# A change to a kernel

A Trainium2 kernel in raw Bass. Each change is traced through the code before it is run; then its result is given, and at the end why.

## The inputs

From the reference program:

~~~python
D_MODEL = 1024
BATCH = 1
SEQ = 512
DEPTH = 1
MEM_TOKENS = 256
N_MEM_HEADS = 4
DH_MEM = 128
MEM_WIDTH = N_MEM_HEADS * DH_MEM
N_DIFF_HEADS = 8
DH_DIFF = 64
DIFF_Q_WIDTH = N_DIFF_HEADS * 2 * DH_DIFF
DIFF_V_WIDTH = N_DIFF_HEADS * 2 * DH_DIFF
Q_BLOCK = 128
POOL_WINDOWS = (2, 4, 8, 16)
POOL_GROUPS = len(POOL_WINDOWS)
POOL_GROUP_WIDTH = 128
POOL_WIDTH = POOL_GROUPS * POOL_GROUP_WIDTH
N_BRANCHES = 3
IN_COLS = 2 * DIFF_Q_WIDTH + DIFF_V_WIDTH + POOL_WIDTH + MEM_WIDTH + N_BRANCHES * D_MODEL
D_FF = 2816
CONV_WIDTH = 3
NORM_EPS = 1e-6
DEPTH_2 = 2
GRID_W = 64
CTX_LEN = 256
HEAD_DIM = 64
ROPE_THETA = 10000.0
EPS = 1e-6
NEG_INF = -1e30
ATTN_SCALE = HEAD_DIM ** -0.5
A_HEADS = 8
A_KV_HEADS = 2
B_HEADS = 8
B_KV_HEADS = 2
B_WINDOW = 128
C_WIDTH = 512
C_CONV = 31
D_HEADS = 8
NA_KH = 8
NA_KW = 16
A_Q = A_HEADS * HEAD_DIM
A_KV = A_KV_HEADS * HEAD_DIM
B_Q = B_HEADS * HEAD_DIM
B_KV = B_KV_HEADS * HEAD_DIM
D_W = D_HEADS * HEAD_DIM
EVEN_IN = sum(EVEN_WIDTHS)
def setup_inputs(seed=0):
    out = dict(first_inputs(seed))
    for name, value in second_inputs(seed + 1).items():
        if name != "x":
            out[name + "_2"] = value
    return out
def setup_inputs(seed=0):
    import zlib
    import numpy as np
    out = dict(_drawn_inputs(seed))
    spreads = {}
    factors = {'lambda_k1': 3.181,
     'lambda_q2': 3.335,
     'norm_mem': 8.0,
     'conv_b': 3.311,
     'ctx_2': 5.928,
     'mod_b_2': 8.0,
     'norm_g_2': 8.0,
     'a_q_gain_2': 8.0,
     'a_k_gain_2': 8.0,
     'b_sink_2': 8.0,
     'c_dw_b_2': 42.828,
     'c_ln_g_2': 22.424,
     'c_ln_b_2': 57.481,
     'd_rpb_2': 8.0}
    for name, (base, spread) in spreads.items():
        noise = np.random.default_rng([zlib.crc32(name.encode()), seed]).standard_normal(out[name].shape)
        drawn = base * np.exp(spread * noise) if base else spread * noise
        out[name] = __import__('jax').numpy.asarray(drawn.astype(out[name].dtype))
    for name, factor in factors.items():
        out[name] = (out[name] * factor).astype(out[name].dtype)
    return out
~~~

## The kernel

This version passes the check below. Parts that the changes do not touch are left out, as marked.

~~~python
import math
from contextlib import contextmanager
import numpy as np
import concourse.bass as bass
from concourse import mybir
from concourse.alu_op_type import AluOpType as ALU
F32 = mybir.dt.float32
F32R = mybir.dt.float32r
ACT = mybir.ActivationFunctionType
AX = mybir.AxisListType.X
P = 128
EPS = 1e-6
D_MODEL, SEQ, MEM, CTX = 1024, 512, 256, 256
DT = D_MODEL // P
# ... lines 15 to 28 left out
MOD_COLS = 256
PLACES = 4
CHUNK = DT * P
ROWS = dict(norm_mix_pre=8, norm_mem=8, norm_mix_post=8, norm_ffn_pre=8, norm_ffn_post=8, pool_scale=4,
            subln_g=1, final_g_2=8, norm_g_2=16, mod_b_2=48, conv_b=44, c_2=8, c_ctx_2=8,
            a_q_gain_2=1, a_k_gain_2=1, c_dw_b_2=4, c_ln_g_2=4, c_ln_b_2=4, conv_w=132, c_dw_w_2=124)
def row_places():
    at, places = 0, {}
    for name, n in ROWS.items():
        places[name] = at
        at += n
    return places, -(-at // P)
def shape_tables():
# ... lines 42 to 80 left out
    for g, w in enumerate(POOL_WINDOWS):
# ... lines 82 to 84 left out
class Signal:
    def __init__(self, nc, name, events):
        self.name, self.events = name, list(events)
        self.sem = nc.alloc_semaphore(name)
        self.at = {e: n + 1 for n, e in enumerate(self.events)}
        self.n = 0
        assert len(self.at) == len(self.events), name
    def __call__(self, *event):
        return self.sem, self.at[event if len(event) > 1 else event[0]]
# ... lines 94 to 97 left out
        return self.sem, 1
ONE = lambda n: [1] * n
GATED_POOL = [1, 1, 2] * 4
JOBS = [("up_", ONE(4)), ("q", ONE(8)), ("k", ONE(8)), ("v", [0, 4] * 4), ("pg", GATED_POOL), ("qm", ONE(4)), ("km", ONE(4)),
        ("vm", [0, 2] * 2), ("agt", ONE(16)), ("mg", GATED_POOL), ("wo", ONE(8)), ("up", ONE(44)), ("dn", ONE(24)),
        ("qA", ONE(4)), ("qB", ONE(4)), ("kvA", ONE(2)), ("kvB", ONE(2)), ("ag", ONE(4)), ("bg", ONE(4)), ("wo2", ONE(8)),
        ("u0", ONE(4)), ("u1", ONE(4)), ("dq", ONE(4)), ("dk", ONE(4)), ("dv", [0, 6] * 2), ("dg", ONE(4)), ("cg", ONE(4)),
        ("wo3", ONE(8))]
BY_ACT = dict(up_="-A-A", q="A" * 8, k="A" * 8, v="A" * 16, pg="AA--" * 4, qm="-A-A", km="-A-A", vm="-A-A", agt="AA--" * 4,
              mg="AA--" * 4, wo="A" * 8, dn="A" * 8, qA="AAAA", qB="AAAA", u0="--AA", u1="--AA", dq="AAAA", dk="AAAA",
              dv="A" * 12)
BY_DVE = dict(up_="D-D-", pg="--DD" * 4, qm="D-D-", km="D-D-", vm="D-D-", agt="--DD" * 4, mg="--DD" * 4, qA="DDDD",
# ... lines 110 to 115 stand in the diff
    return [(job, u) for job, pattern in table.items() for u, c in enumerate(pattern) if c != "-"]
def build(nc, a):
    PE, ACTE, DVE, POOL, SP = nc.tensor, nc.scalar, nc.vector, nc.gpsimd, nc.sync
    base = [(nc.sbuf_base + 63) // 64 * 64]
    def sb(name, shape, dt=F32):
        size = 4 * int(np.prod(shape[1:]))
        at = base[0]
        base[0] += (size + 63) // 64 * 64
        return nc.alloc_sbuf_tensor_at(name, shape, dt, offset=at)
    raw = sb("w_raw", [P, PLACES, CHUNK])
    whi, wlo = sb("w_hi", [P, PLACES, CHUNK], F32R), sb("w_lo", [P, PLACES, CHUNK], F32R)
    X0 = base[0]
# ... lines 128 to 134 left out
    ones = sb("ones", [P, P])
# ... lines 136 to 143 left out
    def region(at):
        pos = [at]
# ... lines 146 to 153 left out
    ps = nc.alloc_psum_tensor("ps", [P, 8 * 512], F32)
    def bank(b, n=512, off=0, parts=P):
        return ps[0:parts, b * 512 + off:b * 512 + off + n]
    def col(name, i=0):
        c = places[name] + i
        return cols[:, c:c + 1]
# ... lines 160 to 180 left out
    vt = put("v_tok", [P, NB, D_MODEL])
    bhi, blo = put("b_hi", [P, 4, SEQ], F32R), put("b_lo", [P, 4, SEQ], F32R)
    assert put.end == G0
    xin = region(R0 + 16384)("x_in", [P, NB, D_MODEL])
# ... lines 185 to 191 left out
    xin2 = region(F0)("x_again", [P, NB, D_MODEL])
# ... lines 193 to 205 left out
    mod_sums = [region(H0)("mod_sums0", [P, 2, MOD_COLS]),
                nc.alloc_sbuf_tensor_at("mod_sums1", [P, 2, MOD_COLS], F32, offset=C0 - 2048)]
    min_ = region(H0 + 2048)("mem_in", [P, CB, D_MODEL])
    om = region(H0 + 2048)("om", [P, NB, MEM_HEADS * P])
    put = region(C0)
    xjunk = [put(f"x_squares{n}", [P, D_MODEL]) for n in range(4)]
    mod_raw = [nc.alloc_sbuf_tensor_at(f"mod_raw{p}", [P, DT * MOD_COLS], F32, offset=C0 + p * 8192) for p in range(2)]
# ... lines 213 to 226 left out
    cin = nc.alloc_sbuf_tensor_at("ctx_in", [P, CB, D_MODEL], F32, offset=C0 - 16384)
# ... lines 228 to 257 left out
    ghi, glo = put("g_hi", [P, DT, ALL], F32R), put("g_lo", [P, DT, ALL], F32R)
# ... lines 259 to 291 left out
    tok = region(O0)("out_tok", [P, NB, D_MODEL])
# ... lines 293 to 295 left out
    for n, at in WORK_AT.items():
        put, width = region(at), CTX if n in ("c0", "c1") else SEQ
# ... lines 298 to 300 left out
    SUM_AT = dict(mix=G0, down=C0 - 16384 + 4 * CB * D_MODEL, layer=rest - 24576, final=R0)
    acc, asq = {}, {}
    for n, at in SUM_AT.items():
        put = region(at)
# ... lines 305 to 310 left out
    wdiag["hx1"], wdiag["final"] = acc["layer"], acc["final"]
# ... lines 312 to 315 left out
    first_chunk, n_chunks, chunk_last, round_after, n_tiles = {}, 0, [], {}, {}
    for job, ends in JOBS:
        first_chunk[job], u = n_chunks, 0
        for c, n in enumerate(ends):
# ... lines 320 to 351 left out
    tile_done = signal("tile_done", [e for job, _ in JOBS for e in each(job, n_tiles[job])])
# ... lines 353 to 367 left out
    squared = signal("squared", [e for n in ("h2", "hx0", "c0", "layer", "c1", "final") for e in each(n, DT)])
    summed = signal("summed", [(n, t) for n in ("mix", "down", "c0", "layer", "c1", "final")
                               for t in range(n in ("c0", "c1"), DT)])
    cleared = signal("cleared", ["mix", "down", "layer", "final"])
# ... lines 372 to 403 left out
    mods = [(layer, m) for layer in range(2) for m in range(MOD_CHUNKS)]
    weighed = signal("weighed", mods)
    product = signal("product", mods)
    mod_set = signal("mod_set", mods)
# ... lines 408 to 441 left out
    gated = [e for job in ("ag", "bg", "dg") for e in each(job, 4)]
# ... lines 443 to 445 left out
    g_lo = signal("g_lo", gated + each("cg", 4))
# ... lines 447 to 466 left out
    def in_ring(name, tiles, emptied, banks=(0, 1, 2, 3)):
        for u in range(tiles):
            b = banks[u % len(banks)]
            BANK[name, u], BEFORE[name, u] = b, holder.get(b)
            EMPTIED[name, u] = emptied(u)
            holder[b] = (name, u)
    def by_table(name):
        return lambda u: [s(name, u) for s in (freed_act, freed_dve) if (name, u) in s.at]
    for name in ("up_", "q", "k", "v"):
        in_ring(name, n_tiles[name], by_table(name))
    TWO = (0, 1)
    in_ring("pool", 4, lambda u: [pool_lo(u)], TWO)
    in_ring("pg", 16, by_table("pg"), TWO)
    in_ring("qm", 4, by_table("qm"), TWO)
    in_ring("mem", 8, lambda u: [n_lo("mem", u)], TWO)
    in_ring("km", 4, by_table("km"), TWO)
    in_ring("vm", 4, by_table("vm"), TWO)
    in_ring("ao", 8, lambda u: [ts_lo("ao", u)], (2, 3))
    in_ring("agt", 16, by_table("agt"), TWO)
    in_ring("om", 4, lambda u: [ts_lo("om", u)], (2, 3))
    in_ring("mg", 16, by_table("mg"), TWO)
    in_ring("wo", 8, by_table("wo"))
    in_ring("x", 8, lambda u: [x_added("mix", u)], (4, 5, 0, 1, 2, 3))
    in_ring("up", 44, lambda u: [ffn_tap(u)])
    in_ring("dn", 8, by_table("dn"))
    in_ring("c", 8, lambda u: [fm_act("c", u)])
    in_ring("qA", 4, by_table("qA"))
# ... lines 494 to 500 stand in the diff
        return BANK[name, u]
    def wait_bank(name, u):
        if BEFORE[name, u]:
            for s in EMPTIED[BEFORE[name, u]]:
                PE.wait_ge(*s)
    def act_step(ins):
        ins.then_inc(act_chain, 1)
        chained["act"] += 1
    def act_after():
        ACTE.wait_ge(act_chain, chained["act"])
    def dve_step(ins):
        ins.then_inc(dve_chain, 1)
# ... lines 513 to 521 left out
    D = D_MODEL
    def at_cols(w, start, end, width=P, r0=0, r1=D_MODEL):
        return [(w[r0:r1, c:c + width], (r1 - r0) // P, width) for c in range(start, end, width)]
    FF = D_FF
    SOURCES = dict(
# ... lines 527 to 536 left out
        dn=[c for t in range(8) for k in range(3)
            for c in at_cols(a["w_down"][0], P * t, P * t + P, P, 8 * k * P, min(8 * k + 8, FT) * P)],
        qA=at_cols(ev, 0, 512), qB=at_cols(ev, 1280, 1792), kvA=at_cols(ev, 512, 768), kvB=at_cols(ev, 1792, 2048),
        ag=at_cols(ev, 768, 1280), bg=at_cols(ev, 2048, 2560), wo2=at_cols(a["ev_w_out_2"][0], 0, 1024),
        u0=at_cols(od, 0, 256) + at_cols(od, 512, 768), u1=at_cols(od, 256, 512) + at_cols(od, 768, 1024),
        dq=at_cols(od, 1536, 2048), dk=at_cols(od, 2048, 2560), dv=at_cols(od, 2560, 3072), dg=at_cols(od, 3072, 3584),
        cg=at_cols(od, 1024, 1536), wo3=at_cols(a["od_w_out_2"][0], 0, 1024))
    CHUNKS = [c for job, _ in JOBS for c in SOURCES[job]]
    assert len(CHUNKS) == n_chunks
    def sp_chunk(c):
        src, kt, n = CHUNKS[c]
        if c >= PLACES:
            SP.wait_ge(*chunk_lo(c - PLACES))
        SP.dma_start(raw[:, c % PLACES, 0:kt * n].rearrange("p (k n) -> p k n", k=kt),
                     src.rearrange("(k p) n -> p k n", p=P)).then_inc(chunk_landed[c % PLACES], 16)
    def sp_mod(layer, m):
        if m == 0 and layer == 0:
# ... lines 554 to 559 stand in the diff
        SP.dma_start(mod_raw[m % 2][:].rearrange("p (k n) -> p k n", k=DT),
                     src.rearrange("(k p) n -> p k n", p=P)).then_inc(mod_landed[m % 2], 16)
    def act_round(c):
        if c >= n_chunks:
            return
        p, n = c % PLACES, CHUNKS[c][1] * CHUNKS[c][2]
        ACTE.wait_ge(chunk_landed[p], 16 * (c // PLACES + 1))
        if c >= PLACES:
            ACTE.wait_ge(*tile_done(*chunk_last[c - PLACES]))
        ACTE.activation(whi[:, p, 0:n], raw[:, p, 0:n], ACT.Copy).then_inc(*chunk_hi.by(c))
    def pool_windows():
        steps = [0]
# ... lines 572 to 580 left out
        for g, w in enumerate(POOL_WINDOWS):
            cur, sh, n = upT[:, g, :], 1, 0
            while sh < w:
                nxt = (s1, s2)[n % 2]
                POOL.wait_ge(pool_step, steps[0])
                step(POOL.tensor_tensor(nxt[:, POOL_PAD:], cur[:, POOL_PAD:], cur[:, POOL_PAD - sh:POOL_PAD + SEQ - sh],
                                        ALU.add))
# ... lines 588 to 599 left out
    def gpsimd_program():
        means = pool_windows()
        for c in range(n_chunks):
# ... lines 603 to 605 left out
            if c >= first_chunk["q"] + 4:
                next(means, None)
# ... lines 608 to 613 left out
    def mm3(out, whi_, wlo_, xhi_, xlo_, first, last, flip=False):
        for n, (w, x) in enumerate(((wlo_, xhi_), (whi_, xlo_), (whi_, xhi_))):
# ... lines 616 to 618 left out
    def pe_tile(job, u, xs, hi, lo, kt, ready=None):
        b = ring_bank(job, u)
        wait_bank(job, u)
        for n, (xh, xl, tok_) in enumerate(xs):
            for k in range(kt):
                if ready:
                    ready(n, k)
# ... lines 626 to 628 left out
        ins.then_inc(*tile_done.by(job, u))
        yield
    def pe_gemm(job, xs, ready=None, after_tile=None):
        for u in range(len(SOURCES[job])):
            c = first_chunk[job] + u
            PE.wait_ge(*chunk_lo(c))
            hi, lo = chunk_views(c)
            for _ in pe_tile(job, u, xs, hi, lo, DT, ready if u == 0 else None):
                yield
            if after_tile:
                after_tile(u)
    def pe_gated_branch(job, bx, kt, before_branch, ready):
        for j in range(4):
            c = first_chunk[job] + len(SOURCES[job]) // 4 * j
# ... lines 643 to 649 left out
            for i in range(2):
# ... lines 651 to 653 left out
                for _ in pe_tile(job, 4 * j + 2 + i, bx, hi, lo, kt, ready if j == i == 0 else None):
                    yield
    def pe_gemm_tokens(job, lhs, after_pair=None):
        for p in range(len(SOURCES[job]) // 2):
            c = first_chunk[job] + 2 * p
            PE.wait_ge(*chunk_lo(c + 1))
            hi, lo = pair_views(c)
            for n, (xh, xl, blk) in enumerate(lhs):
# ... lines 662 to 667 left out
                ins.then_inc(*tile_done.by(job, u))
# ... lines 669 to 689 left out
    def weave(main, side, n_main, n_side):
        done = 0
        for i in range(n_main):
            next(main)
            while (done + 1) * n_main <= (i + 1) * n_side:
                next(side)
                done += 1
        assert done == n_side
        assert next(main, None) is None and next(side, None) is None
    def act_copy(job, u, dst, src, scale=1.0):
        ACTE.wait_ge(*tile_done(job, u))
        ACTE.activation(dst, src, ACT.Copy, scale=scale).then_inc(*freed_act.by(job, u))
    def dve_copy(job, u, dst, src, scale=None):
        DVE.wait_ge(*tile_done(job, u))
# ... lines 704 to 707 left out
    def run(steps):
        for _ in steps:
            pass
# ... lines 711 to 716 left out
    T_COPIED = dict(qm=(qmT, SEQ, 0, P ** -0.5), up_=(upT, SEQ, POOL_PAD, None), km=(kmT, MEM, 0, None))
    def act_copied(job):
        dst, n, at, scale = T_COPIED[job]
        def evict(u):
            if u % 2:
                act_copy(job, u, dst[:, u, at:at + n], bank(ring_bank(job, u), n), 1.0 if scale is None else scale)
        return act_take(job, evict, always if n == SEQ else lambda u: False)
    def dve_copied(job):
        dst, n, at, scale = T_COPIED[job]
        def evict(u):
            if u % 2 == 0:
                dve_copy(job, u, dst[:, u, at:at + n], bank(ring_bank(job, u), n), scale)
# ... lines 729 to 775 left out
    def act_squares(name, src, ready):
        ACTE.preload_act_table(ACT.Sqrt)
        for t in range(DT):
            ready(t)
# ... lines 780 to 782 left out
    def pe_sum_squares(name):
        for t in range(DT):
            PE.wait_ge(*squared(name, t))
            for b in range(NB):
                ins = PE.matmul(bank(7, 1, b), wsq[name][t % 2][:, b * P:(b + 1) * P], ones[:, 0:1],
# ... lines 788 to 795 left out
    def dve_squares_summed(name):
        for t in range(1, DT):
# ... lines 798 to 800 left out
            DVE.tensor_tensor(wdiag[name][:], wdiag[name][:], wsq[name][t % 2][:],
                              ALU.add).then_inc(*summed.by(name, t))
    def pe_sum_of_sum(name, sum_, last):
        PE.wait_ge(*last)
        nb = tokens(name) // P
        for b in range(nb):
            ins = PE.matmul(bank(7, 1, b), sum_[:, b * P:(b + 1) * P], ones[:, 0:1], start=b == 0, stop=True,
                            skip_group_check=True)
        ins.then_inc(*sqsum.by(name, DT - 1))
    def act_rms(name, preload=True):
# ... lines 811 to 814 left out
        ACTE.activation(statistics(name)[0][:, 0:nb], bank(7, nb), ACT.Sqrt, scale=1.0 / D_MODEL,
# ... lines 816 to 828 left out
    def pe_spread(name, b):
        PE.wait_ge(*diag(name))
        PE.matmul(bank(b, tokens(name)), ones[:], wdiag[name][:]).then_inc(*spread.by(name))
# ... lines 832 to 840 left out
    def dve_apply(name, src, hi, lo, b, gain_of, shift_of=None):
        n = tokens(name)
        def low(t):
# ... lines 844 to 847 left out
            else:
                DVE.scalar_tensor_tensor(lo[:, t, 0:n], wtmp[name][t % 3][:], shift_of(t), h, ALU.add,
# ... lines 850 to 863 left out
    def dve_add_square(name, u):
# ... lines 865 to 868 left out
        DVE.tensor_tensor(acc[name][:], acc[name][:], asq[name][u % 2][:], ALU.add).then_inc(*summed.by(name, u))
    def dve_add_normed(name, y, gain_name, old=None):
        DVE.wait_ge(*spread(name))
        for t in range(DT + 1):
            if t < DT:
                if t >= 2:
                    DVE.wait_ge(*x_added(name, t - 2))
                dve_step(DVE.scalar_tensor_tensor(wtmp[name][t % 2][:], y[:, t, :], col(gain_name, t), bank(6),
                                                  ALU.mult, ALU.mult))
            if t:
# ... lines 879 to 883 left out
                DVE.tensor_tensor(xT[:, t - 1, :], x_old, wtmp[name][(t - 1) % 2][:],
                                  ALU.add).then_inc(*x_added.by(name, t - 1))
    n_inputs = [0]
    def sp_start():
        SP.dma_start(hgain, a["norm_mix_pre"][0].rearrange("(t p) -> p t", p=P),
                     allow_slow_non_contiguous=True).then_inc(gain_landed, 16)
        SP.dma_start(ident[:], a["t_ident"]).then_inc(ident_landed, 16)
        for b in range(NB):
            SP.dma_start(xin[:, b, :], a["x"][0][b * P:(b + 1) * P, :]).then_inc(x_landed[b], 16)
# ... lines 893 to 895 left out
        SP.dma_start(min_[:], a["mem"][0].rearrange("(b p) d -> p b d", p=P)).then_inc(mem_landed, 16)
        sp_chunk(3)
    def sp_inputs():
        def load(dst, src):
            SP.dma_start(dst, src).then_inc(inputs_landed, 16)
            n_inputs[0] += 16
        def load_rows(name, src):
            r, n, done = places[name], src.shape[0], 0
            while done < n:
                g, p = (r + done) // P, (r + done) % P
                k = min(n - done, P - p)
                load(rows[p:p + k, g, :], src[done:done + k, :])
                done += k
        SP.wait_ge(*consts_set("rows"))
        for name in ("c_2", "mod_b_2", "norm_mix_pre", "norm_mem", "norm_mix_post", "norm_ffn_pre", "norm_ffn_post", "conv_b",
# ... lines 911 to 921 left out
        for n, name in enumerate(("lambda_q1", "lambda_k1", "lambda_q2", "lambda_k2")):
# ... lines 923 to 932 left out
    def act_rms_of_rows(name, src, b, landed):
# ... lines 934 to 938 left out
        ACTE.activation(rms_[:, b:b + 1], hs[:, i:i + 1], ACT.Sqrt, scale=1.0 / D_MODEL, bias=eps).then_inc(*rms.by(name, b))
# ... lines 940 to 961 left out
    def dve_start():
# ... lines 963 to 965 left out
        DVE.memset(ones[:], 1.0)
# ... lines 967 to 975 left out
    def pe_columns():
# ... lines 977 to 983 left out
        PE.matmul(bank(4, 16), ones[0:1, :], rowvec[0:1, :]).then_inc(*lam_spread.by(0))
    def act_columns():
# ... lines 986 to 990 left out
        for n, name in enumerate(("c_2", "c_ctx_2")):
# ... lines 992 to 995 left out
    def dve_columns():
# ... lines 997 to 1001 left out
        DVE.tensor_reduce(rowvec[0:1, 10:12], lamrow[:, 0:4:2, :], AX, ALU.add).then_inc(*lam_summed.by("sum"))
        DVE.wait_ge(*cond_turned(0))
        for n, name in enumerate(("c_2", "c_ctx_2")):
            dve_step(DVE.scalar_tensor_tensor(cond[:, :, n], cond_tanh[:, :, n], 1.0,
                                              cols[:, places[name]:places[name] + DT], ALU.add, ALU.mult))
        dve_after()
        dve_step(DVE.tensor_scalar(cond, cond, 0.5, None, ALU.mult))
        DVE.tensor_scalar(qgain, col("a_q_gain_2"), HEAD ** -0.5, None, ALU.mult)
        DVE.tensor_scalar(subg, col("subln_g"), 1.0 - LAM_INIT, None, ALU.mult)
# ... lines 1011 to 1013 left out
        DVE.tensor_scalar(rowvec[0:1, 0:1], rowvec[0:1, 14:15], LAM_INIT, None, ALU.add).then_inc(*lam_summed.by("row"))
# ... lines 1015 to 1018 left out
    def pe_first_projections():
        pe_x()
        up_ = pe_gemm("up_", X, ready=lambda n, k: PE.wait_ge(*n_lo("h", k)))
        for _ in range(4):
            next(up_)
        pe_columns()
        run(up_)
        def with_mod(m0):
            def after(u):
                if u % 2:
                    pe_product(0, m0 + u // 2)
            return after
        PE.wait_ge(*lam_summed("cols"))
        run(pe_gemm("q", X, after_tile=with_mod(0)))
        run(pe_gemm("k", X, after_tile=with_mod(4)))
        run(pe_gemm_tokens("v", TOKENS["v"], after_pair=lambda p: pe_product(0, 8 + p)))
    def act_first_projections():
        up_ = act_copied("up_")
        for _ in range(4):
            next(up_)
# ... lines 1039 to 1043 left out
        ACTE.wait_ge(*product(0, MOD_CHUNKS - 1))
        ACTE.dma_start(dist[:], a["t_distance"]).then_inc(dist_landed, 16)
    def dve_first_projections():
        up_ = dve_copied("up_")
        for _ in range(4):
            next(up_)
# ... lines 1050 to 1055 left out
        for m in range(MOD_CHUNKS):
            dve_weigh(0, m)
            dve_mod_set(0, m)
    def pe_attention(x_, us, probs, probsT, before=lambda s: None):
        n = len(us)
        for s in range(n + 4):
# ... lines 1062 to 1084 left out
            if 0 <= s - 3 < n:
# ... lines 1086 to 1090 left out
                for k, v_ in enumerate(u["values"]):
# ... lines 1092 to 1100 left out
    def dve_attention(x_, us, probsT, scale=1.0, before=lambda s: None):
        n = len(us)
        for s in range(n + 4):
            if s < n:
                before(s)
            if 0 <= s - 1 < n:
# ... lines 1107 to 1112 left out
                if u.get("bias"):
                    for off, w, bias in u["bias"]:
                        dst = ps[:, b * 512 + off:b * 512 + off + w]
                        dve_step(DVE.tensor_tensor(dst, dst, bias, ALU.add))
# ... lines 1117 to 1133 left out
            if 0 <= s - 2 < n:
# ... lines 1135 to 1140 left out
                if "sink" in u:
                    dve_step(DVE.tensor_tensor(total, total, esink, ALU.add))
# ... lines 1143 to 1178 left out
    mod_flat = modT[:].rearrange("p l t c -> p (l t) c")
    def dve_weigh(layer, m):
        DVE.wait_ge(mod_landed[m % 2], 16 * (layer * MOD_CHUNKS // 2 + m // 2 + 1))
        if m >= 1:
            DVE.wait_ge(*product(layer, m - 1))
        w = mod_raw[m % 2][:].rearrange("p (k n) -> p k n", k=DT)
        at = chained["dve"]
        for k in range(DT):
            for n in range(2):
                out, c = mod_sums[layer][:, n, :], cond[:, k, n:n + 1]
                if k == 0:
                    dve_step(DVE.tensor_scalar(out, w[:, k, :], c, None, ALU.mult))
                else:
                    DVE.wait_ge(dve_chain, at + 2 * k + n - 1)
                    ins = DVE.scalar_tensor_tensor(out, w[:, k, :], c, out, ALU.mult, ALU.add)
                    if (k, n) == (DT - 1, 1):
# ... lines 1195 to 1213 stand in the diff
        return u % NB, u // NB, (u % NB + 1) * P
    def d_stats(u):
        return sm[:, 6 * (u % 5):6 * (u % 5) + 6]
    def d_bank(u, c):
        return 2 + 2 * (u % 2) + c
    d_out_bank = bank(7, P)
    def pe_diff():
        PE.wait_ge(*freed_act("k", 7))
        PE.wait_ge(*freed_act("v", 15))
        PE.wait_ge(*mod_set(0, MOD_CHUNKS - 1))
        for s in range(N_D + 7):
            if s < N_D:
# ... lines 1226 to 1274 left out
    def dve_diff():
        DVE.wait_ge(dist_landed, 16)
        for s in range(N_D + 7):
# ... lines 1278 to 1282 left out
            if 0 <= s - 1 < N_D:
# ... lines 1284 to 1290 left out
                for c in range(2):
                    ins = DVE.scalar_tensor_tensor(S[:, c, 0:n], dist[:, (NB - 1 - i) * P:(NB - 1 - i) * P + n],
                                                   slopes[:, e:e + 1], bank(d_bank(u, c), n), ALU.mult, ALU.add)
# ... lines 1294 to 1296 left out
            if 0 <= s - 2 < N_D:
# ... lines 1298 to 1304 left out
                DVE.scalar_tensor_tensor(S[:, 0, 0:n], S[:, 1, 0:n], st_[:, 5:6], S[:, 0, 0:n], ALU.mult,
                                         ALU.add).then_inc(*d_comb.by(u))
            yield
    def act_gated_branch(job, after=lambda u: None, before_branch=lambda: None):
        def evict(u):
            fm = u // 4 * 2 + u % 2
            if u % 4 < 2:
# ... lines 1312 to 1315 left out
                ACTE.wait_ge(*tile_done(job, u))
# ... lines 1317 to 1322 left out
    def dve_gated_branch(job, after=lambda u: None, before_branch=lambda: None):
        def evict(u):
# ... lines 1325 to 1330 left out
            DVE.wait_ge(*tile_done(job, u))
            DVE.wait_ge(*freed_act(job, u - 2))
            DVE.scalar_tensor_tensor(g, g, 1.0, bank(ring_bank(job, u)), ALU.add, ALU.mult).then_inc(*freed_dve.by(job, u))
# ... lines 1334 to 1336 left out
            else:
                ins = DVE.scalar_tensor_tensor(mixT[:, fm, :], g, 0.5, mixT[:, fm, :], ALU.mult, ALU.add)
# ... lines 1339 to 1348 left out
    def act_pool():
        for g in range(4):
            ACTE.wait_ge(*pooled(g))
            ACTE.activation(bhi[:, g, :], bank(ring_bank("pool", g)), ACT.Identity, scale=col("pool_scale", g),
                            bias=zero1).then_inc(*pool_hi.by(g))
            yield
    def dve_pool():
        for g in range(4):
            DVE.wait_ge(*pool_hi(g))
            DVE.scalar_tensor_tensor(blo[:, g, :], bank(ring_bank("pool", g)), col("pool_scale", g), f(bhi[:, g, :]),
# ... lines 1359 to 1369 left out
    def act_mem():
        ACTE.wait_ge(*tile_done("pg", 15))
        for t in range(DT):
            ACTE.wait_ge(*m_turned(t))
            ACTE.activation(mhi[:, t, :], bank(ring_bank("mem", t), MEM), ACT.Identity, scale=col("norm_mem", t),
# ... lines 1375 to 1377 left out
    def dve_mem():
# ... lines 1379 to 1382 left out
        for t in range(DT):
            DVE.wait_ge(*n_hi("mem", t))
            DVE.scalar_tensor_tensor(mlo[:, t, :], bank(ring_bank("mem", t), MEM), col("norm_mem", t), f(mhi[:, t, :]),
# ... lines 1386 to 1389 left out
    def pe_beside_diff():
# ... lines 1391 to 1393 left out
        yield from pe_gemm("km", M, ready=lambda n, k: PE.wait_ge(*n_lo("mem", k)))
# ... lines 1395 to 1421 left out
    def pe_branches():
# ... lines 1423 to 1432 left out
        at = pe_gated_branch("agt", [(ahi, alo, SEQ)], DT, lambda: pe_token_to_split(
            "ao", lambda t, k: qT[:, t, k * P:(k + 1) * P], DT, lambda t: head_scaled(t)),
            lambda n, k: PE.wait_ge(*ts_lo("ao", k)))
        for _ in range(5):
            next(at)
        weave(at, pe_attention("mem", mem_units, mprobs, mprobsT, before), 27, 20)
# ... lines 1439 to 1441 left out
    def act_branches():
# ... lines 1443 to 1445 left out
        at = act_gated_branch("agt", before_branch=lambda: act_token_to_split("ao", ahi, DT, subg))
        for _ in range(5):
            next(at)
        weave(at, act_attention("mem", mem_units, mprobs, mprobsT), 27, 20)
        def split(u):
            if u % 4 >= 2:
                t = u // 4 * 2 + u % 2
                if t == 0:
                    ACTE.wait_ge(*tile_done("agt", 15))
# ... lines 1455 to 1457 left out
    def dve_branches():
# ... lines 1459 to 1465 left out
        at = dve_gated_branch("agt", before_branch=lambda: dve_token_to_split("ao", ahi, alo, DT, subg))
        for _ in range(5):
            next(at)
        weave(at, dve_attention("mem", mem_units, mprobsT), 27, 20)
# ... lines 1470 to 1474 left out
    def pe_mix():
        run(pe_gemm("wo", [(ahi, alo, SEQ)], ready=lambda n, k: PE.wait_ge(*mx_lo(k))))
# ... lines 1477 to 1487 left out
    def act_mix():
        def evict(u):
            b = bank(ring_bank("wo", u))
            ACTE.wait_ge(*tile_done("wo", u))
# ... lines 1492 to 1503 left out
    def dve_mix():
# ... lines 1505 to 1513 left out
        dve_apply("h2", xT, hhi, hlo, 5, lambda t: col("norm_ffn_pre", t))
    def pe_ffn():
        run(pe_gemm("up", X, ready=lambda n, k: PE.wait_ge(*n_lo("h2", k))))
        PE.wait_ge(*ffn_lo(FT - 1))
        for c in range(24):
            u, kk = divmod(c, 3)
            PE.wait_ge(*chunk_lo(first_chunk["dn"] + c))
            hi, lo = chunk_views(first_chunk["dn"] + c)
            if kk == 0:
                wait_bank("dn", u)
            for k in range(min(8, FT - 8 * kk)):
                kf = 8 * kk + k
# ... lines 1526 to 1533 stand in the diff
        def evict(n):
            i, u = divmod(n, 4)
            t = 2 * i + u % 2 + (FT if u >= 2 else 0)
            w, j = cbuf[u][:], 2 * i + u - 2
            ACTE.wait_ge(*tile_done("up", n))
            if i >= 1 and u < 2:
                ACTE.wait_ge(*ffn_gelu(j))
            if i >= 1 and u >= 2:
                ACTE.wait_ge(*ffn_lo(j - 2))
            ACTE.activation(w, bank(ring_bank("up", n)), ACT.Identity, scale=col("conv_w", t + 4 * FT),
                            bias=col("conv_b", t)).then_inc(*ffn_id.by(n))
            if u < 2:
# ... lines 1546 to 1556 left out
        def evict_down(c):
            u, kk = divmod(c, 3)
            if kk < 2:
                return
            b = bank(ring_bank("dn", u))
            ACTE.wait_ge(*tile_done("dn", c))
# ... lines 1563 to 1565 left out
            ACTE.activation(asq["down"][u % 2][:], b, ACT.Square).then_inc(*freed_act.by("dn", u))
        run(act_take("dn", evict_down))
        act_rms("ffn")
    def dve_ffn():
        def evict(n):
# ... lines 1571 to 1575 left out
            dve_step(DVE.scalar_tensor_tensor(w[:, 1:], b[:, 0:SEQ - 1], col("conv_w", t + 2 * FT), w[:, 1:], ALU.mult,
                                              ALU.add))
            dve_after()
            DVE.scalar_tensor_tensor(w[:, 2:], b[:, 0:SEQ - 2], col("conv_w", t), w[:, 2:], ALU.mult,
                                     ALU.add).then_inc(*ffn_tap.by(n))
            if u >= 2:
                DVE.wait_ge(*ffn_tap(n))
                DVE.wait_ge(*ffn_gelu(j))
                DVE.tensor_tensor(w[:], w[:], gel[u - 2][:], ALU.mult).then_inc(*ffn_prod.by(j))
                DVE.wait_ge(*ffn_hi(j))
                DVE.tensor_tensor(flo[:, j, :], w[:], f(fhi[:, j, :]), ALU.subtract).then_inc(*ffn_lo.by(j))
        run(dve_take("up", evict))
        DVE.wait_ge(*tile_done("up", 43))
# ... lines 1589 to 1601 stand in the diff
    def shift(layer, cond_):
        return lambda t: modT[:, layer, t, cond_:cond_ + 1]
    def modulated_gain(layer, cond_):
        return lambda t: gsc[:, 2 * layer + cond_, t:t + 1]
    A_tiles = [qT3["A"][:, n, :] for n in range(4)] + [kk_["A"][:]]
    ROPED = dict([(("A", n), A_tiles[n]) for n in range(5)] + [(("B", n), qT3["B"][:, n, :]) for n in range(4)] +
                 [(("B", 4), kk_["B"][:])])
    ROPE_BANK = {e: 4 + b for e, b in zip(ROPES, (0, 1, 0, 1, 0, 1, 0, 1, 0, 1))}
    def pe_rope(x_, n):
        i = ROPES.index((x_, n))
        if i >= 2:
            PE.wait_ge(*rope_freed(*ROPES[i - 2]))
        PE.matmul(bank(ROPE_BANK[x_, n]), rotm[:], ROPED[x_, n][:, CTX:]).then_inc(*rope_turned.by(x_, n))
    def dve_rope(x_, n):
# ... lines 1616 to 1624 left out
        DVE.tensor_tensor(s, s, w, ALU.add).then_inc(*roped.by(x_, n))
    def pe_keys_values(x_, between):
        job = "kv" + x_
        c = first_chunk[job]
        PE.wait_ge(*chunk_lo(c))
        hi, lo = chunk_views(c)
        for n, (xh, xl, tok_) in enumerate(XC):
# ... lines 1632 to 1635 left out
        ins.then_inc(*tile_done.by(job, 0))
# ... lines 1637 to 1639 left out
        for n, (xh, xl, blk) in enumerate([(hhi, hlo, b) for b in range(NB)] + [(chi, clo, b) for b in range(CB)]):
# ... lines 1641 to 1646 left out
        ins.then_inc(*tile_done.by(job, 1))
    def act_keys(x_):
        job = "kv" + x_
        ACTE.wait_ge(*tile_done(job, 0))
        ACTE.activation(kk_[x_][:, CTX:], bank(ring_bank(job, 0)), ACT.Copy)
        ACTE.activation(kk_[x_][:, 0:CTX], bank(ring_bank(job, 1), CTX), ACT.Copy).then_inc(*kv_taken.by(x_, 0))
        act_round(first_chunk[job] + 3)
    def act_values(x_):
        job = "kv" + x_
        v_ = v3[x_][:].rearrange("p b n -> p (b n)")
        ACTE.wait_ge(*tile_done(job, 1))
        ACTE.activation(v_[:, CTX:], bank(ring_bank(job, 2)), ACT.Copy)
        ACTE.activation(v_[:, 0:CTX], bank(ring_bank(job, 3), CTX), ACT.Copy).then_inc(*kv_taken.by(x_, 1))
        act_round(first_chunk[job] + 4)
    def pe_even_projections():
# ... lines 1662 to 1668 left out
        for n, (xh, xl, tok_) in enumerate(XC):
# ... lines 1670 to 1672 left out
            for u in range(4):
                c = first_chunk["qA"] + u
# ... lines 1675 to 1683 left out
                if n == 1:
                    ins.then_inc(*tile_done.by("qA", u))
# ... lines 1686 to 1719 left out
    def act_even_projections():
# ... lines 1721 to 1724 left out
        act_round(first_chunk["qA"] + 3)
# ... lines 1726 to 1732 left out
        def evict_a(u):
            ACTE.wait_ge(*tile_done("qA", u))
# ... lines 1735 to 1759 left out
        if x_ == "A":
            ACTE.wait_ge(*roped("A", 4))
        ACTE.wait_ge(*keys_cleared(x_))
        for kv, h in ((0, 1), (1, 0), (1, 1)):
            ins = ACTE.activation(keys_of[x_][kv][h][h * HEAD:(h + 1) * HEAD, :], kk_[x_][kv * HEAD:(kv + 1) * HEAD, :],
                                  ACT.Copy)
        ins.then_inc(*keys_moved.by(x_))
    def dve_clear_keys(x_):
        for kv, h in ((0, 1), (1, 0), (1, 1)):
            ins = DVE.memset(keys_of[x_][kv][h][(1 - h) * HEAD:(2 - h) * HEAD, :], 0.0)
        ins.then_inc(*keys_cleared.by(x_))
    def dve_set_keys(x_):
# ... lines 1772 to 1778 stand in the diff
                dve_step(DVE.scalar_tensor_tensor(gsc[:, 2 * layer + cn, :], modT[:, layer, DT:2 * DT, cn], 1.0,
                                                  cols[:, g0:g0 + DT], ALU.add, ALU.mult))
        dve_rstd("hx0")
        dve_after()
        dve_diag("hx0")
        dve_apply("hx0", xT, hhi, hlo, 5, modulated_gain(0, 0), shift(0, 0))
        dve_squares_summed("c0")
        dve_rstd("c0")
        dve_diag("c0")
        dve_apply("c0", cT, chi, clo, 6, modulated_gain(0, 1), shift(0, 1))
        def evict_a(u):
            DVE.wait_ge(*tile_done("qA", u))
# ... lines 1791 to 1801 left out
        for n in range(6):
            if n < 5:
                b, t = (6, 0)[n % 2], order[n]
                DVE.wait_ge(*inv_spread(n))
                DVE.scalar_tensor_tensor(A_tiles[t], A_tiles[t], qgain if t < 4 else col("a_k_gain_2"),
# ... lines 1807 to 1869 left out
    GATED = [("ag", u) for u in range(4)] + [("bg", u) for u in range(4)]
# ... lines 1871 to 1875 left out
    def pe_gated(job, xs, src, n_blocks, between={}):
        for u in range(4):
            c, b = first_chunk[job] + u, 4 * (u % 2)
# ... lines 1879 to 1882 left out
            for n, (xh, xl, tok_) in enumerate(xs):
# ... lines 1884 to 1889 left out
            ins.then_inc(*tile_done.by(job, u))
# ... lines 1891 to 1895 left out
    def act_gated(job, hi_, tile_of, silu_, prod_, tot, between={}):
        def evict(u):
            if u in between:
                between[u]()
            ACTE.wait_ge(*tile_done(job, u))
            if g_free(job, u):
                ACTE.wait_ge(*g_lo(*g_free(job, u)))
# ... lines 1903 to 1908 left out
    def dve_gated(job, hi_, lo_, tile_of, silu_, prod_, tot, between={}):
        def evict(u):
# ... lines 1911 to 1914 left out
            for off, n, gb, ab in gate_parts(u, tot):
                ins = DVE.scalar_tensor_tensor(S_[:, off:off + n], S_[:, off:off + n], 1.0, bank(gb, n), ALU.add, ALU.mult)
            dve_step(ins)
            dve_after()
            if g_free(job, u):
                DVE.wait_ge(*g_lo(*g_free(job, u)))
# ... lines 1921 to 1924 left out
            DVE.tensor_tensor(lo_[:, tile_of(u), :], R_[:, 0:tot], f(hi_[:, tile_of(u), :]),
                              ALU.subtract).then_inc(*g_lo.by(job, u))
# ... lines 1927 to 1936 left out
    def dve_residual(job, name, layer, ctx):
        def evict(u):
            b = ring_bank(job, u)
            DVE.wait_ge(*tile_done(job, u))
            ins = DVE.scalar_tensor_tensor(xT[:, u, :], bank(b), modT[:, layer, 16 + u, 0:1], xT[:, u, :], ALU.mult, ALU.add)
            if ctx:
                ins = DVE.scalar_tensor_tensor(cT[:, u, :], bank(4 + b, CTX), modT[:, layer, 16 + u, 1:2], cT[:, u, :],
                                               ALU.mult, ALU.add)
            ins.then_inc(*freed_dve.by(job, u))
            DVE.wait_ge(*squared(name, u))
            dve_add_square(name, u)
        return dve_take(job, evict)
    class Tail:
        def __init__(self, t, start):
            self.t, self.start = t, start
# ... lines 1952 to 1964 stand in the diff
        run(act_gated("bg", ghi, lambda u: 4 + u, silu_t, silu_t, ALL))
        run(act_residual("wo2", "layer"))
    def dve_even_out():
# ... lines 1968 to 1975 stand in the diff
        pe_sum_of_sum("c1", wdiag["c1"], summed("c1", DT - 1))
        pe_spread("c1", 6)
        run(pe_gemm("u1", X))
        run(pe_gemm("dq", X))
        run(pe_gemm("dk", XC, ready=lambda n, k: PE.wait_ge(*n_lo(("hx1", "c1")[n], k))))
        run(pe_gemm_tokens("dv", TOKENS["dv"]))
        PE.wait_ge(*convolved(0))
        PE.wait_ge(*freed_act("dv", 11))
        for t in range(CT):
            ins = PE.matmul(bank(7), ones[:], yc[:, t, :], start=t == 0, stop=t == CT - 1)
        ins.then_inc(*conv_summed.by(0))
    def act_glu(i):
        job = f"u{i}"
        def evict(u):
            if u < 2:
                return
            ACTE.wait_ge(*tile_done(job, u))
# ... lines 1993 to 1996 left out
    def dve_glu(i):
        job = f"u{i}"
        def evict(u):
# ... lines 2000 to 2006 left out
            dve_step(DVE.scalar_tensor_tensor(w, utmp[u - 2][:], 1.0, w, ALU.add, ALU.mult))
# ... lines 2008 to 2010 left out
    def act_odd_projections():
# ... lines 2012 to 2019 left out
        def evict_dk(u):
            b = ring_bank("dk", u)
            ACTE.wait_ge(*tile_done("dk", u))
# ... lines 2023 to 2026 left out
    def dve_odd_projections():
# ... lines 2028 to 2039 left out
        for t in range(CT):
            for n in range(CONV_TAPS):
                wcol, src = col("c_dw_w_2", n * CT + t), uT[:, t, n:n + SEQ]
                if n == 0:
                    dve_step(DVE.tensor_scalar(yc[:, t, :], src, wcol, col("c_dw_b_2", t), ALU.mult, ALU.add))
                    continue
                dve_after()
                ins = DVE.scalar_tensor_tensor(yc[:, t, :], src, wcol, yc[:, t, :], ALU.mult, ALU.add)
# ... lines 2048 to 2091 left out
    def dve_odd_attention():
        def prepare(head):
# ... lines 2094 to 2102 left out
            DVE.tensor_tensor(g, g, mk, ALU.add).then_inc(*head_ready.by(head))
# ... lines 2104 to 2119 left out
    def pe_ln_variance():
        for t in range(CT):
            PE.wait_ge(*(ln_squared_dve if t % 2 else ln_squared_act)(t))
            for b in range(NB):
                ins = PE.matmul(bank(7, 1, b), sqc[t][:, b * P:(b + 1) * P], ones[:, 0:1], start=t == 0 and b == 0,
# ... lines 2125 to 2130 left out
    def pe_ln_spread():
        PE.wait_ge(*ln_diag(0))
        PE.matmul(bank(5), ones[:], sqc[0][:]).then_inc(*ln_spread.by(0))
    def dve_ln_scale():
# ... lines 2135 to 2141 left out
        for t in range(CT):
            DVE.scalar_tensor_tensor(yc[:, t, :], yc[:, t, :], col("c_ln_g_2", t), bank(5), ALU.mult,
                                     ALU.mult).then_inc(*ln_scaled.by(t))
    def act_ln_silu():
        for t in range(CT):
            ACTE.wait_ge(*ln_scaled(t))
            act_step(ACTE.activation(yc[:, t, :], yc[:, t, :], ACT.Identity, bias=col("c_ln_b_2", t)))
# ... lines 2149 to 2152 left out
    def dve_ln_silu():
        for t in range(CT):
            DVE.wait_ge(*ln_tanh(t))
            DVE.scalar_tensor_tensor(yc[:, t, :], sqc[2 + t % 2][:], 1.0, yc[:, t, :], ALU.add,
                                     ALU.mult).then_inc(*ln_silu.by(t))
    def pe_odd_out():
# ... lines 2159 to 2162 left out
        def ready(n, k):
            if k < 4:
                PE.wait_ge(*g_lo("cg", k))
        run(pe_gemm("wo3", [(ohi, olo, SEQ)], ready=ready))
    def act_odd_out():
# ... lines 2168 to 2172 left out
        def evict(u):
            ACTE.wait_ge(*tile_done("cg", u))
            ACTE.wait_ge(*(g_lo("cg", u - 2) if u >= 2 else g_lo("dg", u + 2)))
# ... lines 2176 to 2180 left out
    def dve_odd_out():
# ... lines 2182 to 2186 left out
        def evict(u):
            b = bank(ring_bank("cg", u))
            DVE.wait_ge(*g_tanh("cg", u))
            DVE.scalar_tensor_tensor(sg[u % 2][:], sg[u % 2][:], 1.0, b, ALU.add, ALU.mult).then_inc(*freed_dve.by("cg", u))
            DVE.wait_ge(*freed_dve("cg", u))
            DVE.wait_ge(*ln_silu(u))
            DVE.wait_ge(*(g_lo("cg", u - 2) if u >= 2 else g_lo("dg", u + 2)))
# ... lines 2194 to 2196 left out
            DVE.tensor_tensor(olo[:, u, :], pg[u % 2][:], f(ohi[:, u, :]), ALU.subtract).then_inc(*g_lo.by("cg", u))
        run(dve_take("cg", evict))
        dve_clear("final")
        run(dve_residual("wo3", "final", 1, False))
# ... lines 2201 to 2212 left out
    def act_end():
        act_rms("final")
        ACTE.wait_ge(*tile_done("wo3", 7))
# ... lines 2216 to 2219 left out
    def dve_end():
        dve_rstd("final")
        dve_diag("final")
        DVE.wait_ge(*spread("final"))
        for t in range(DT):
            DVE.scalar_tensor_tensor(xT[:, t, :], xT[:, t, :], col("final_g_2", t), bank(6), ALU.mult,
                                     ALU.mult).then_inc(*f_scaled.by(t))
    def sp_end():
        for half in range(2):
            SP.wait_ge(*f_copied(4 * half + 3))
            cs = slice(half * 512, (half + 1) * 512)
            SP.dma_start(a["out"][0][:, cs].rearrange("(b p) d -> p b d", p=P), tok[:, :, cs]).then_inc(out_stored, 16)
        SP.wait_ge(out_stored, 32)
    def sync_program():
# ... lines 2234 to 2240 stand in the diff
                sp_mod(*mod_at[c])
            if c == first_chunk["wo"] + 4:
                SP.wait_ge(*tile_done("mg", 15))
                SP.dma_start(xin2[:], a["x"][0].rearrange("(b p) d -> p b d", p=P)).then_inc(again_landed, 16)
        sp_end()
    def tensor_program():
        pe_first_projections()
        pe_diff_stage()
        pe_branches()
        pe_mix()
        pe_ffn()
        pe_even_projections()
# ... lines 2253 to 2293 left out
INPUTS = ["x", "mem", "norm_mix_pre", "w_in", "lambda_q1", "lambda_k1", "lambda_q2", "lambda_k2", "subln_g",
          "w_attn_branch", "pool_w", "pool_scale", "w_pool_branch", "norm_mem", "w_mem_kv", "w_mem_branch", "w_out",
          "norm_mix_post", "norm_ffn_pre", "w_up", "conv_w", "conv_b", "w_down", "norm_ffn_post", "c_2", "ctx_2",
          "c_ctx_2", "mod_w_2", "mod_b_2", "norm_g_2", "ev_w_in_2", "ev_w_out_2", "a_q_gain_2", "a_k_gain_2",
          "b_sink_2", "od_w_in_2", "od_w_out_2", "c_dw_w_2", "c_dw_b_2", "c_ln_g_2", "c_ln_b_2", "final_g_2"]
def kernel(**inputs):
# ... lines 2300 to 2306 left out
    for n, v in shape_tables().items():
        arrays["t_" + n] = np.ascontiguousarray(v)
    nc = bacc.Bacc("TRN2", target_bir_lowering=False, num_devices=1)
    aps = {n: nc.dram_tensor("in_" + n, v.shape, mybir.dt.from_np(v.dtype), kind="ExternalInput").ap()
           for n, v in arrays.items()}
    aps["out"] = nc.dram_tensor("out_0", (1, SEQ, D_MODEL), F32, kind="ExternalOutput").ap()
    build(nc, aps)
    r = run_bass_kernel_spmd(nc, [{"in_" + n: v for n, v in arrays.items()}], core_ids=[0])
    return r.results[0]["out_0"]
~~~

## The check

Each version is built for the chip and then run in the instruction-level simulator with its race detector on. The run must end, and the outputs must be finite and agree with the reference within bounds. A version can fail by a data race, a semaphore race, a deadlock, NaN or inf, wrong values, a read of memory that it has not written, or a refusal by the build. The simulator fills memory that was never written with NaN and refuses most reads of bytes that still belong to an earlier tile.

## Change 1, to the kernel above

~~~diff
--- before.py
+++ after.py
@@ -110,6 +110,7 @@
               qB="DDDD", wo2="D" * 8, u0="DD--", u1="DD--", cg="DDDD", wo3="D" * 8)
 NORMS = ("h", "mem", "mix", "h2", "ffn", "hx0", "c0", "hx1", "c1", "final")
 MOD_CHUNKS = 3 * D_MODEL // MOD_COLS
+MOD_LATE = 2 * D_MODEL // MOD_COLS
 def each(name, n, start=0):
     return [(name, i) for i in range(start, n)]
 def taken(table):
@@ -494,7 +495,7 @@
     in_ring("qB", 4, by_table("qB"))
     in_ring("kvA", 4, lambda u: [kv_taken("A", u // 2)])
     in_ring("kvB", 4, lambda u: [kv_taken("B", u // 2)])
-    in_ring("wo2", 8, by_table("wo2"))
+    in_ring("wo2", 8, by_table("wo2"), (0, 1, 2))
     for name, n in (("u0", 4), ("u1", 4), ("dq", 4), ("dk", 4), ("dv", 12), ("cg", 4), ("wo3", 8)):
         in_ring(name, n, by_table(name))
     def ring_bank(name, u):
@@ -554,6 +555,8 @@
             SP.wait_ge(*rms("mem", CB - 1))
         if m == 0 and layer == 1:
             SP.wait_ge(*ffn_lo(FT - 1))
+        if m == MOD_LATE and layer == 1:
+            SP.wait_ge(*tile_done("bg", 3))
         if m >= 2:
             SP.wait_ge(*weighed(layer, m - 2))
         src = a["mod_w_2"][layer][:, m * MOD_COLS:(m + 1) * MOD_COLS]
@@ -1195,19 +1198,21 @@
                         ins.then_inc(*weighed.by(layer, m))
                     else:
                         dve_step(ins)
+    def mod_bank(layer, m):
+        return (3, 7)[m % 2] if layer == 1 and m >= MOD_LATE else 4 + m % 2
     def pe_product(layer, m):
         PE.wait_ge(*weighed(layer, m))
         if m >= 2:
             PE.wait_ge(*mod_set(layer, m - 2))
         for o in range(2):
             for n in range(2):
-                ins = PE.matmul(bank(4 + m % 2, 1, 2 * o + n), mod_sums[layer][:, n, o * P:(o + 1) * P], ones[:, 0:1])
+                ins = PE.matmul(bank(mod_bank(layer, m), 1, 2 * o + n), mod_sums[layer][:, n, o * P:(o + 1) * P], ones[:, 0:1])
         ins.then_inc(*product.by(layer, m))
     def dve_mod_set(layer, m):
         DVE.wait_ge(*product(layer, m))
         for o in range(2):
             t = layer * 3 * DT + 2 * m + o
-            ins = DVE.tensor_scalar(mod_flat[:, t, :], bank(4 + m % 2, 2, 2 * o), col("mod_b_2", t), None, ALU.add)
+            ins = DVE.tensor_scalar(mod_flat[:, t, :], bank(mod_bank(layer, m), 2, 2 * o), col("mod_b_2", t), None, ALU.add)
         ins.then_inc(*mod_set.by(layer, m))
     N_D = DIFF_HEADS * NB
     def d_where(u):
@@ -1526,8 +1531,8 @@
                 ins = mm3(bank(ring_bank("dn", u)), hi[:, k, :], lo[:, k, :], fhi[:, kf, :], flo[:, kf, :], kf == 0,
                           kf == FT - 1)
             ins.then_inc(*tile_done.by("dn", c))
-            if c % 2:
-                pe_product(1, c // 2)
+            if kk == 2:
+                pe_product(1, u)
         pe_sum_of_sum("ffn", acc["down"], summed("down", DT - 1))
         pe_spread("ffn", 6)
     def act_ffn():
@@ -1589,13 +1594,12 @@
         dve_clear("down")
         for c in range(24):
             u, kk = divmod(c, 3)
-            if c % 2 == 0:
-                dve_weigh(1, c // 2)
+            if kk == 0:
+                dve_weigh(1, u)
             if kk == 2:
                 DVE.wait_ge(*freed_act("dn", u))
                 dve_add_square("down", u)
-            if c % 2:
-                dve_mod_set(1, c // 2)
+                dve_mod_set(1, u)
         dve_rstd("ffn")
         dve_diag("ffn")
         dve_add_normed("ffn", ydn, "norm_ffn_post")
@@ -1772,7 +1776,7 @@
         DVE.wait_ge(*keys_moved(x_))
         DVE.memset(kk_[x_][HEAD:2 * HEAD, :], 0.0).then_inc(*keys_set.by(x_))
     def dve_even_projections():
-        DVE.wait_ge(*mod_set(1, MOD_CHUNKS - 1))
+        DVE.wait_ge(*mod_set(1, MOD_LATE - 1))
         for layer in range(2):
             for cn in range(2):
                 g0 = places["norm_g_2"] + layer * DT
@@ -1952,13 +1956,17 @@
         def __getitem__(self, k):
             p_, k_, s_ = k
             return self.t[p_, k_, self.start + s_.start:self.start + s_.stop]
+    LATE_WEIGHED, LATE_PRODUCT = {0: 0, 1: 2, 2: 4, 3: 6}, {2: 0, 4: 1, 6: 2, 7: 3}
+    def late_product(u):
+        if u in LATE_PRODUCT:
+            pe_product(1, MOD_LATE + LATE_PRODUCT[u])
     def pe_even_out():
         PE.wait_ge(*attended("B", 47))
         pe_gated("ag", XC, ao2["A"], 6)
         pe_gated("bg", XC, ao2["B"], 6)
         PE.wait_ge(*g_prod("bg", 3))
         run(pe_gemm("wo2", [(Tail(ghi, CTX), Tail(glo, CTX), SEQ), (Tail(ghi, 0), Tail(glo, 0), CTX)],
-                    ready=lambda n, k: PE.wait_ge(*g_lo(("ag", "bg")[k // 4], k % 4))))
+                    ready=lambda n, k: PE.wait_ge(*g_lo(("ag", "bg")[k // 4], k % 4)), after_tile=late_product))
     def act_even_out():
         ACTE.wait_ge(*attended("B", 47))
         run(act_gated("ag", ghi, lambda u: u, silu_t, silu_t, ALL))
@@ -1968,8 +1976,17 @@
         run(dve_gated("ag", ghi, glo, lambda u: u, silu_t, silu_t, ALL))
         run(dve_gated("bg", ghi, glo, lambda u: 4 + u, silu_t, silu_t, ALL))
         dve_clear("layer")
-        run(dve_residual("wo2", "layer", 0, True))
+        done = dve_residual("wo2", "layer", 0, True)
+        for u in range(DT):
+            for m, at in LATE_WEIGHED.items():
+                if at == u:
+                    if m:
+                        dve_mod_set(1, MOD_LATE + m - 1)
+                    dve_weigh(1, MOD_LATE + m)
+            next(done)
+        dve_mod_set(1, MOD_CHUNKS - 1)
     def pe_odd_projections():
+        PE.wait_ge(*mod_set(1, MOD_CHUNKS - 1))
         pe_sum_of_sum("hx1", acc["layer"], summed("layer", DT - 1))
         pe_spread("hx1", 5)
         run(pe_gemm("u0", X, ready=lambda n, k: PE.wait_ge(*n_lo("hx1", k))))
@@ -2234,7 +2251,8 @@
         sp_start()
         sp_inputs()
         mod_at = {first_chunk["q"] + 2 * m: (0, m) for m in range(MOD_CHUNKS)}
-        mod_at.update({first_chunk["dn"] + 2 * m + 4: (1, m) for m in range(MOD_CHUNKS)})
+        mod_at.update({first_chunk["dn"] + max(3 * m + 2, 4): (1, m) for m in range(MOD_LATE)})
+        mod_at.update({first_chunk["wo2"] + n: (1, MOD_LATE + m) for m, n in enumerate((4, 5, 8, 9))})
         for c in range(PLACES, n_chunks):
             sp_chunk(c)
             if c in mod_at:
~~~

### Trace

1. The hunks in order:
   - `MOD_LATE = 2*1024//256 = 8`, and `MOD_CHUNKS` is 12.
   - The `wo2` ring becomes banks (0,1,2).
   - SP gains `SP.wait_ge(*tile_done("bg", 3))` before layer 1 chunk 8.
   - `mod_bank` sends layer 1, m 8..11, to banks 3 and 7. Both the product write and the `dve_mod_set` read use it.
   - The `dn` loop on PE and DVE handles m = u, 0..7, once per three chunks.
   - `dve_even_projections` waits for `mod_set(1, 7)`.
   - In the `wo2` stage PE runs products 8..11 after tiles 2, 4, 6, 7. DVE weighs 8..11 before tiles 0, 2, 4, 6, and sets them at 2, 4, 6 and the end.
   - PE waits for `mod_set(1, 11)` in `pe_odd_projections`.
   - SP's `mod_at` table moves.

2. Does anything read late columns too early? Chunk m writes flat rows 24*layer + 2m + o. For layer 1, m 0..7 gives t 0..15 and m 8..11 gives t 16..23. `gsc` reads `modT[:, layer, DT:2*DT]`, t 8..15. `shift` reads t, 0..7. Rows 16+u of layer 1 are read by `dve_residual("wo3", "final", 1, False)`, long after the last `dve_mod_set`. `wo2` uses layer 0 rows. The split matches the readers.

3. SP keys in the `dn` stage, `max(3*m+2, 4)`: 4, 5, 8, 11, 14, 17, 20, 23. They are distinct, so no dictionary entry is lost. Late keys are wo2+4, +5, +8, +9. `wo2` has 8 chunks, so the last two fall on `u0` chunks 0 and 1, which exist. All twelve loads are issued in ascending order of m.

4. Landing counts. `dve_weigh(1, m)` waits for 16*(6 + m//2 + 1). For m=0 that is 112 on slot 0, after six layer 0 loads and one more. For m=8 it is 176, the 11th load on slot 0. For m=11 it is 192 on slot 1, the 12th. Each load m from 2 on waits for `weighed(layer, m-2)`, and layer 1's first two come behind SP's wait for `ffn_lo(FT - 1)`, on DVE's queue after all layer 0 weighing, so the loads of one slot never overlap in flight, and a full multiple of 16 means all data landed.

5. Can the `dn` stage hang? First trip: DVE weighs 0. SP issued its load after `sp_chunk(dn+4)`, which needs only `chunk_lo(dn)`, and after `ffn_lo(21)`, already on DVE's queue. PE does tiles 0, 1, 2 and product 0. DVE waits for `freed_act("dn",0)`, adds the square, then sets 0. Middle, m=3: the load follows chunk dn+11, needing `chunk_lo(dn+7)`, hence tile 3. PE needs `weighed(1,3)` only after tile 11. Last, m=7: the load follows chunk dn+23, needing tile 15 at most, and PE needs it after tile 23. Product u waits for `mod_set(1,u-2)`, which sits earlier on DVE. No cycle.

6. Ring of `wo2`: banks 0,1,2,0,1,2,0,1. Context tiles go to 4+b, as `bank(4 + b, CTX)` in `dve_residual` reads, so 4,5,6. `wait_bank` for tile 3 waits for `freed_dve("wo2",0)`; that increment follows both the `bank(b)` and `bank(4+b)` reads. Banks 3 and 7 are left out of the ring.

7. Is anyone still reading banks 3 or 7 from the gated jobs? `pe_gated` has `b = ... 4 * (u % 2)`, so bg 2 and bg 3 may use them. PE passes `PE.wait_ge(*g_prod("bg", 3))` before the first `wo2` tile. Moreover `weighed(1,8)` comes from DVE after all of `dve_gated("bg")`. Product 8 waits for it, so bank 3 is drained. Bank 7 follows later on the same PE queue.

8. Product reuse: m=10 returns to bank 3 and waits for `mod_set(1,8)`; m=11 returns to bank 7 and waits for `mod_set(1,9)`. Each matmul starts its own group in a separate column. The Trainium skill's PSUM page says `first_mm` clears bits and not data, so four finished columns in one bank keep their values.

9. Deadlock in `wo2`, first trips. DVE u=0: weigh 8 needs SP at wo2+4, which needs `chunk_lo(wo2)` and bg 3. Neither depends on DVE's `wo2` work. DVE frees 0 and 1. PE does tiles 0, 1, 2 with no `wo2` bank wait, then product 8. DVE u=2: set 8, weigh 9 (loaded at wo2+5), free 2 and 3.

10. Middle: PE tile 3 needs free 0, tile 4 needs free 1, then product 9 waits for `weighed(1,9)`, which DVE issues before its u=2 eviction. DVE u=4: set 9, then weigh 10. Its load is behind `sp_chunk(wo2+8)`, needing `chunk_lo(wo2+4)`. That takes the weight place used by wo2 0, whose tile is done. The round call inside `act_take` is not printed; a lookahead of four would put it after eviction 0, already passed. SP also needs `weighed(1,8)`, done.

11. Last: PE tiles 5 and 6 need frees 2 and 3; product 10 follows. DVE u=6: set 10, weigh 11, loaded behind wo2+9, which needs `chunk_lo(wo2+5)` and `weighed(1,9)`. PE tile 7 needs free 4, issued before u=6. Product 11 follows tile 7, and DVE's final `dve_mod_set(1, 11)` ends it. No cycle. `next(done)` runs eight times for eight tiles.

12. `mod_sums[1]` has one buffer. Weigh m waits for `product(layer, m-1)`, so no overwrite precedes PE's read. Chain counts still come from `at = chained["dve"]`, read when each weigh is emitted, so interleaving residual steps does not shift them.

13. Do banks 3 and 7 conflict after `wo2`? `pe_sum_of_sum("hx1")` writes bank 7 and `u0` tile 3 may write bank 3. The new `PE.wait_ge(*mod_set(1, MOD_CHUNKS - 1))` stands before both. During `wo2` no printed PE line sums into bank 7.

14. SBUF: `mod_raw` occupies C0..C0+16384 and `mod_sums1` C0-2048..C0, now live during `wo2`. The tenants of those bytes in the even stage are in left-out layout lines. If they are operands PE reads in `bg`, such as `chi`, `clo` or `ao2`, the bg 3 wait closes it, because the skill's TensorE page says matmuls complete in program order. If scratch such as `silu_t` lay there it would race; no printed line shows that. Known neighbours end short of it: `cin` at C0-16384 takes 8192 bytes, and the `down` sums start at C0-8192.

15. Later writers of C0: normalised outputs `hx1` and `c1` need statistics that PE issues after the `mod_set(1,11)` wait, so all reads of `mod_raw` and `mod_sums1` have ended.

16. Weighing: the printed waits close landing, bank, ring and cycle questions. The riskiest new access is the DMA of chunk 8 into `mod_raw[0]`, closed by `SP.wait_ge(*tile_done("bg", 3))` as far as the layout is visible. An overlap in the hidden layout that this wait does not order would be a data race. The forecast is a pass.

Verdict before the run: it passes the check (chance of passing: 77 in 100).

### Result

The version passed the check. It also gave the right result on a Trainium2 chip.

## Why change 1 passed

A near version failed with a data race:

~~~text
PsumBankConflict: PSUM bank conflict (core 0): PE WRITE(ps) and the earlier DVE READ(ps) both use PSUM bank 7, partitions 0-31, and nothing orders them: the earlier instruction is DVE instruction #1764 and engine PE is only synchronized with DVE instructions through #1762.
Prior Instruction I-19056 : DVE TensorScalarPtr out=[dt.float32@mod_T_65_set+94:[[96, 128], [1, 2]]] in=[dt.float32@ps_set+3586:[[4096, 128], [1, 2]], dt.float32@cols_57_set+116:[[512, 128], [1, 1]]] op0=AluOpType.add reverse0=False op1=AluOpType.bypass reverse1=False apply_transpose=False is_tensor_scalar_addr=False is_scalar_tensor_tensor=False is_tensor_tensor_scan=False negate_second_output=False  update:S[mod_set]++1
[cut]
~~~

From that version to this one:

~~~diff
--- before.py
+++ after.py
@@ -1987,4 +1987,5 @@
         dve_mod_set(1, MOD_CHUNKS - 1)
     def pe_odd_projections():
+        PE.wait_ge(*mod_set(1, MOD_CHUNKS - 1))
         pe_sum_of_sum("hx1", acc["layer"], summed("layer", DT - 1))
         pe_spread("hx1", 5)
~~~

The easiest place to break is bank 7 at the end of the `wo2` stage. `mod_bank` sends layer 1, m=11 to bank 7. DVE ends with `dve_mod_set(1, MOD_CHUNKS - 1)`, issued after the eighth `next(done)`, so after the increment of `summed("layer", 7)`. PE then enters `pe_sum_of_sum("hx1", ...)`, which writes `bank(7, 1, b)` and waits only for that `summed` event. That wait says nothing about the later DVE reads.

The added `PE.wait_ge(*mod_set(1, MOD_CHUNKS - 1))` closes the gap, since the increment is attached to the last read.

The near version lacks only this line. Its message names DVE #1764 reading `ps_set+3586`: 7*512 + 2, column 2 of bank 7, so o=1. The output at `+94` is flat row 47 = 24 + 22 + 1, so m=11. PE is synchronized only through #1762, likely the last `summed` increment. The PE write is likely the first matmul of that sum.

The rule is in the message and in the Trainium skill's PSUM page: two engines on one bank and quadrant must be ordered, even at different columns. Before the change, the products used banks 4 and 5 and were all set inside the `dn` loop, so no such read met this write.

The trace in hindsight. The forecast was right. Step 13 decided it: it names the `pe_sum_of_sum("hx1")` write of bank 7 and the new wait before it. It does not spell out that `summed("layer", 7)` fires before the last set; the near run shows that.



Step 14 rests on layout lines left out, step 15 on unseen placements of the normalised outputs, and step 10 on the unprinted round call in `act_take`. The simulator pass settles those doubts for the simulator: no race over `mod_raw` or `mod_sums1`, and no cycle through SP. The chip run gave the right result.

To carry over. When work is moved to another PSUM bank and its last reader now comes after the event that the bank's next writer waits for, check that the writer also waits for that reader. Different columns of one bank and quadrant do not make it safe.
